# A change to a kernel

A Trainium2 kernel in raw Bass. Each change is traced through the code before it is run; then its result is given, and at the end why.

## The inputs

From the reference program:

~~~python
D_MODEL = 2048
BATCH = 1
SEQ = 256
DEPTH = 1
DEC_BATCH = 8
DEC_SEQ = 1
PAST_LEN = 2048
PAGE_SIZE = 128
D_MIX = D_MODEL
D_HGRN = D_MIX // 2
HGRN_DK = 128
HGRN_DV = 128
HGRN_HEADS = D_HGRN // HGRN_DV
D_FORGET = HGRN_HEADS * HGRN_DK
D_POOL = D_MIX - D_HGRN
POOL_WINDOWS = (2, 4, 8, 16)
N_POOL = len(POOL_WINDOWS)
D_PG = D_POOL // N_POOL
POOL_BUF = max(POOL_WINDOWS) - 1
D_IN = 2 * D_FORGET + 2 * D_HGRN + D_POOL
D_FF = -(-(8 * D_MODEL) // (3 * 256)) * 256
PLE_DIM = 256
CHUNK = 16
EPS = 1e-6
kernel_name = "hymba_hgrn2_multiscale_pool_decoder"
_drawn_inputs = setup_inputs
def setup_inputs(seed: int = 0) -> dict:
    key = jax.random.key(seed)
    ks = jax.random.split(key, 20)
    f32 = jnp.float32
    def nrm(k, shape, scale):
        return jax.random.normal(k, shape, f32) * scale
    def gain(k, shape):
        return 1.0 + 0.02 * jax.random.normal(k, shape, f32)
    return {
        'x_prompt': nrm(ks[0], (BATCH, SEQ, D_MODEL), 1.0),
        'x_sample': nrm(ks[1], (DEC_BATCH, DEC_SEQ, D_MODEL), 1.0),
        'state_hgrn': nrm(ks[2], (DEPTH, DEC_BATCH, HGRN_HEADS, HGRN_DK, HGRN_DV), 0.5),
        'state_pool': nrm(ks[3], (DEPTH, DEC_BATCH, POOL_BUF, D_POOL), 1.0),
        'p_prompt': nrm(ks[4], (DEPTH, BATCH, SEQ, PLE_DIM), 1.0),
        'p_sample': nrm(ks[5], (DEPTH, DEC_BATCH, DEC_SEQ, PLE_DIM), 1.0),
        'g_mix': gain(ks[6], (DEPTH, D_MODEL)),
        'w_in': nrm(ks[7], (DEPTH, D_MODEL, D_IN), D_MODEL ** -0.5),
        'lb_logits': nrm(ks[8], (DEPTH, D_FORGET), 0.5),
        'g_head': gain(ks[9], (DEPTH, HGRN_DV)),
        'w_pool': nrm(ks[10], (DEPTH, N_POOL, D_PG, D_PG), D_PG ** -0.5),
        'pool_scale': gain(ks[11], (DEPTH, D_POOL)),
        'w_out': nrm(ks[12], (DEPTH, D_MIX, D_MODEL), D_MIX ** -0.5),
        'g_ffn': gain(ks[13], (DEPTH, D_MODEL)),
        'w_gate_up': nrm(ks[14], (DEPTH, D_MODEL, 2 * D_FF), D_MODEL ** -0.5),
        'w_down': nrm(ks[15], (DEPTH, D_FF, D_MODEL), D_FF ** -0.5),
        'w_ple': nrm(ks[16], (DEPTH, PLE_DIM, D_MODEL), PLE_DIM ** -0.5),
        'g_ple': gain(ks[17], (DEPTH, D_MODEL)),
        'w_ple_gate': nrm(ks[18], (DEPTH, D_MODEL, D_MODEL), D_MODEL ** -0.5),
        'g_final': gain(ks[19], (D_MODEL,)),
    }
def setup_inputs(seed=0):
    import zlib
    import numpy as np
    out = dict(_drawn_inputs(seed))
    spreads = {}
    factors = {'g_head': 7.106, 'pool_scale': 5.444, 'g_ffn': 4.746, 'g_ple': 7.438, 'g_final': 2.91}
    for name, (base, spread) in spreads.items():
        noise = np.random.default_rng([zlib.crc32(name.encode()), seed]).standard_normal(out[name].shape)
        drawn = base * np.exp(spread * noise) if base else spread * noise
        out[name] = __import__('jax').numpy.asarray(drawn.astype(out[name].dtype))
    for name, factor in factors.items():
        out[name] = (out[name] * factor).astype(out[name].dtype)
    return out
~~~

## The kernel

This version passes the check below. Parts that the changes do not touch are left out, as marked.

~~~python
from contextlib import ExitStack
import numpy as np
import concourse.bass as bass
from concourse import mybir
ALU = mybir.AluOpType
ACT = mybir.ActivationFunctionType
F32 = mybir.dt.float32
F16 = mybir.dt.float16
U8 = mybir.dt.uint8
P = 128
D = 2048
KT = D // P
SEQ = 256
NSAMP = 8
TOK = SEQ + NSAMP
HEADS = 8
DK = 128
PAIRS = HEADS // 2
# ... lines 19 to 24 left out
EPS = 1e-6
LEVELS = 8
# ... lines 27 to 32 left out
WSCALE = 1024.0
NSCALE = 8.0
HSCALE = 0.25
C_N = 1.0 / (WSCALE * NSCALE)
C_FFN = C_N
# ... lines 38 to 43 stand in the diff
for _name, _n in VEC_ROWS:
    VEC_AT[_name] = (sum(n for _, n in VEC_ROWS[:len(VEC_AT)]), _n)
NVEC = sum(n for _, n in VEC_ROWS)
class Stage:
    def __init__(self, prev, groups, bpg, closed=False, vstep=None, after_pad=False, dmas=1):
# ... lines 49 to 93 left out
SIG_FFN = 6 * TPG
SIG_GATE = SIG_FFN + 2 * S_FFN.groups
IN_COLS = (0, 2, 4, 1, 3, 5, 8, 9, 6, 7)
IN_KIND = ("q", "f", "v", "q", "f", "v", "u", "u", "g", "g")
IN_HALF = (0, 0, 0, 1, 1, 1, 0, 1, 0, 1)
# ... lines 99 to 106 stand in the diff
for _b in range(IN_BLOCKS):
    for _c in range(QUADS):
        _r = _b - QUAD_AT[_c]
        if _r == 0:
            JOBS += [(f"dg_{_c}_{a}", "dve") for a in range(2)]
        elif _r in range(2, 16, 2):
            JOBS += [(f"lv_{_c}_{_r // 2 - 1}", "dve")]
        elif _r in (9, 11):
            JOBS += [(f"vt_{2 * _c + (_r - 9) // 2}", "act")]
        elif _r == 16:
            JOBS += [(f"cr_{_c}", "act")]
        elif _r in (18, 19):
            JOBS += [(f"ks_{2 * _c + _r - 18}", "act")]
        elif _r in (20, 21):
            JOBS += [(f"o_{2 * _c + _r - 20}", "act")]
        elif _r == 22:
            JOBS += [(f"sf_{_c}", "act")]
    for _p in range(PAIRS):
# ... lines 125 to 133 stand in the diff
    if _b in U_LAST_AT:
        JOBS += [(f"ut_{U_LAST_AT.index(_b)}", "act")]
    if _b == OSS_AT:
        JOBS += [("oss", "dve")]
    if _b in O_NORM_AT:
        JOBS += [(f"ot_{O_NORM_AT.index(_b)}", "dve")]
JOBS += [(f"xt_{k}", "act") for k in range(KT // 2)]
JOBS += [(f"ot_{j}", "dve") for j in range(2, PAIRS)]
JOBS += [(f"xt_{k}", "act") for k in range(KT // 2, KT)]
# ... lines 143 to 146 left out
JOB = {name: n for n, (name, _) in enumerate(JOBS)}
JOB_BANKS = 4
MASKS = P + (LEVELS - 1) * (P // 2)
def job_value(name):
    return JOB[name] + 1
def drained_value(n):
    return sum(e == JOBS[n][1] for _, e in JOBS[:n + 1])
def drain_of(name):
    return JOBS[JOB[name]][1], drained_value(JOB[name])
def build(nc, io):
    with ExitStack() as ctx:
        def sb(name, shape, dt=F32):
            return ctx.enter_context(nc.sbuf_tensor(name, shape, dt))
        def sem(name):
            return ctx.enter_context(nc.semaphore(name))
# ... lines 162 to 165 left out
        mix = sb("mix", [P, KT * TOK])
        xe = sb("xe", [P, 3 * D])
        big = sb("big", [P, 6 * HEADS * TOK])
        hid = sb("hid", [P, KT * TOK])
# ... lines 170 to 179 left out
        q_all, f_all, k_all, v_all, sg_all, u_all = (part(n) for n in range(6))
# ... lines 181 to 187 left out
        ple_smp = big[0:NSAMP, 3 * D + 2 * PLE:3 * D + 3 * PLE]
# ... lines 189 to 191 left out
        e_sq, e_ssq = mix[:, 0:TOK], mix[:, TOK:2 * TOK]
        y_tok = big[:, 0:2 * D].rearrange("p (a d) -> p a d", a=2)
        y_smp = big[0:NSAMP, 2 * D:3 * D]
        pd_hi = big[:, 0:HEADS * TOK // 2].bitcast(F16).rearrange("p (k t) -> p k t", t=TOK)
        pd_lo = big[:, HEADS * TOK // 2:HEADS * TOK].bitcast(F16).rearrange("p (k t) -> p k t", t=TOK)
# ... lines 197 to 204 stand in the diff
        u_last = hid[0:POOL_BUF + NSAMP, 3136:4160]
# ... lines 206 to 211 stand in the diff
        a32 = sb("a32", [P, 2, TOK])
        tg32 = sb("tg32", [P, 2, TOK])
        ident = sb("ident", [P, P])
        ones = sb("ones", [P, P])
        ident16 = sb("ident16", [P, P], F16)
        masks = sb("masks", [P, MASKS], U8)
        rcnt = sb("rcnt", [P, 4, 16])
        win_sel = sb("win_sel", [NSAMP * POOL_BUF, 4, NSAMP])
# ... lines 220 to 228 left out
        rt = sb("rt", [P, HEADS * 2])
        ss_o = sb("ss_o", [P, HEADS, 2])
        rs_o = sb("rs_o", [P, HEADS, 2])
        o_smp = sb("o_smp", [P, HEADS, NSAMP])
        o_sq = sb("o_sq", [P, HEADS, NSAMP])
        o_ms = sb("o_ms", [P, HEADS, NSAMP])
# ... lines 235 to 240 left out
        wrk = ctx.enter_context(nc.psum_tensor("wrk", [P, JOB_BANKS, 512], F32))
        landed = [sem(f"landed{s}") for s in range(RAW_SLOTS)]
        hi_done, lo_done, used = sem("hi_done"), sem("lo_done"), sem("used")
        acc_done, acc_free = sem("acc_done"), sem("acc_free")
        gate_ready = sem("gate_ready")
        job_done = sem("job_done")
        drained = {"act": sem("drained_act"), "dve": sem("drained_dve")}
        x_in = [sem("x_in0"), sem("x_in1"), sem("x_in_smp")]
        id_in, c_in, v_in, p_in, buf_in = sem("id_in"), sem("c_in"), sem("v_in"), sem("p_in"), sem("buf_in")
        state_in = [sem("state_in0"), sem("state_in1")]
        state_out = [sem("state_out0"), sem("state_out1")]
        stored, buf_stored = sem("stored"), sem("buf_stored")
# ... lines 253 to 258 stand in the diff
        mix_tmp, mix_hi, mix_ready = sem("mix_tmp"), sem("mix_hi"), sem("mix_ready")
        chain = sem("chain")
        esum_ready, hsq_ready, diag_ready = sem("esum_ready"), sem("hsq_ready"), sem("diag_ready")
        out_chain, ffn_chain, down_chain, gate_chain = (sem(n) for n in ("out_chain", "ffn_chain", "down_chain", "gate_chain"))
        e_rstd, e_ready, osq_ready, kv4_ready, xn_bc, rs_final = sem("e_rstd"), sem("e_ready"), sem("osq_ready"), sem("kv4_ready"), sem("xn_bc"), sem("rs_final")
        y_scaled = sem("y_scaled")
        rs0_ready, xn_act = sem("rs0_ready"), sem("xn_act")
        ff_ready, hg_ready, xn_o = sem("ff_ready"), sem("hg_ready"), sem("xn_o")
# ... lines 267 to 269 left out
        def y_out(eng, k, scaled):
            name = f"yt_{k}"
            eng.wait_ge(job_done, job_value(name))
# ... lines 273 to 275 left out
            scaled(y_smp[:, cols], ps[0:NSAMP, SEQ:SEQ + P], rs[0:NSAMP, 2:3] if k >= Y_EARLY else 1.0).then_inc(drained[JOBS[JOB[name]][1]], 1)
# ... lines 277 to 279 left out
        def rows(ap):
# ... lines 281 to 286 left out
        def _(sp):
# ... lines 288 to 309 left out
            sp.dma_start(x_tok[:, 1, :], io["x_prompt"][0, P:SEQ, :]).then_inc(x_in[1], 16)
# ... lines 311 to 331 left out
            for c in range(2):
                if c == 0:
                    sp.wait_ge(y_scaled, 3)
                else:
                    sp.wait_ge(drained["dve"], drain_of(f"yt_{KT - 2}")[1])
                    sp.wait_ge(drained["act"], drain_of(f"yt_{KT - 1}")[1])
# ... lines 338 to 344 left out
            sp.wait_ge(state_out[0], 16 * PAIRS)
            sp.wait_ge(state_out[1], 16 * PAIRS)
        @block.gpsimd
        def _(pool):
# ... lines 349 to 370 left out
                last = nc.gpsimd.memset(win[n][:, :, 0:WPAD], 0.0)
            last.then_inc(zero_ready, 1)
            for p in range(PAIRS):
                for h in (2 * p, 2 * p + 1):
                    pool.wait_ge(drained["dve"], drain_of(f"ou_{p}_3")[1])
# ... lines 376 to 383 stand in the diff
                    pool.wait_ge(job_done, job_value("sb"))
                    nc.gpsimd.memset(kv_wide[1], 0.0).then_inc(zero_ready, 1)
            pool.wait_ge(drained["act"], drain_of("ut_1")[1])
            pool.dma_start(io["new_pool_prompt"][0, 0, :, :], u_last[0:POOL_BUF, :]).then_inc(buf_stored, 16)
            pool.dma_start(io["new_pool_sample"][0, :, POOL_BUF - 1, :], u_last[POOL_BUF:, :]).then_inc(buf_stored, 16)
        @block.scalar
        def _(act):
# ... lines 391 to 415 left out
            def wait_job(name):
                act.wait_ge(job_done, job_value(name))
# ... lines 418 to 426 left out
            act.wait_ge(mean_ready, 1)
            nc.scalar.activation(rs[:], rs[:], ACT.Sqrt).then_inc(rstd_ready, 1)
            act.wait_ge(rs0_ready, 1)
            nc.scalar.activation(xn_tok[:, 1, :], x_tok[:, 1, :], ACT.Copy, scale=rs[:, 1:2]).then_inc(xn_act, 1)
# ... lines 431 to 438 left out
            nc.scalar.activation(lbt[:, 1, :], lbt[:, 0, :], ACT.Exp).then_inc(rstd_ready, 1)
# ... lines 440 to 448 left out
            def quad_part(c, r):
                if r in (9, 11):
                    name = f"vt_{2 * c + (r - 9) // 2}"
                    wait_job(name)
                    nc.scalar.activation(v_tok[:, r - 9:r - 7], wrk[:, JOB[name] % JOB_BANKS, :]
                                         .rearrange("p (h a v) -> p h a v", h=2, a=2), ACT.Copy).then_inc(drained["act"], 1)
                elif r == 16:
                    wait_job(f"cr_{c}")
                    nc.scalar.activation(scores[:, 2], wrk[:, JOB[f"cr_{c}"] % JOB_BANKS, :]
                                         .rearrange("p (h t) -> p h t", h=4), ACT.Copy).then_inc(drained["act"], 1)
                elif r in (18, 19):
                    name = f"ks_{2 * c + r - 18}"
                    wait_job(name)
                    nc.scalar.activation(k_end_tok[:, 2 * r - 36:2 * r - 34], wrk[:, JOB[name] % JOB_BANKS, :]
                                         .rearrange("p (h a v) -> p h a v", h=2, a=2), ACT.Copy).then_inc(drained["act"], 1)
                elif r in (20, 21):
                    p = 2 * c + r - 20
                    wait_job(f"o_{p}")
                    if p:
                        act.wait_ge(drained["act"], drain_of(f"o_{p - 1}")[1])
# ... lines 469 to 473 left out
                    nc.scalar.activation(o_tok[:, 2 * p:2 * p + 2], o_ps, ACT.Copy).then_inc(drained["act"], 1)
                elif r == 22:
# ... lines 476 to 478 left out
                    nc.scalar.activation(s_final[:], wrk[:, JOB[f"sf_{c}"] % JOB_BANKS, :]
                                         .rearrange("p (h v) -> p h v", h=4), ACT.Copy).then_inc(drained["act"], 1)
                    act.wait_ge(drained["act"], drain_of(f"sf_{c}")[1])
                    act.dma_start(io["new_hgrn_prompt"][0, 0, 4 * c:4 * c + 4].rearrange("h d v -> d h v"), s_final[:])\
                        .then_inc(sf_out, 16)
# ... lines 484 to 494 stand in the diff
                    .then_inc(drained["act"], 1)
            def mix_high(j):
                act.wait_ge(mix_tmp, j + 1)
                nc.scalar.activation(m_hi[:, 2 * j:2 * j + 2, 0:SEQ], (a32, tg32)[j % 2][:, :, 0:SEQ], ACT.Copy)\
                    .then_inc(mix_hi, 1)
            for b in range(IN_BLOCKS):
# ... lines 501 to 508 left out
                for p in range(PAIRS):
                    sample_part(p, b - SAMPLE_AT[p])
                if b in U_LAST_AT:
                    n = U_LAST_AT.index(b)
                    wait_job(f"ut_{n}")
                    nc.scalar.activation(u_last[:, n * 512:(n + 1) * 512],
                                         wrk[0:POOL_BUF + NSAMP, JOB[f"ut_{n}"] % JOB_BANKS, :], ACT.Copy)\
                        .then_inc(drained["act"], 1)
                if b == 70:
                    act.wait_ge(pool_ready, len(WINDOWS))
# ... lines 519 to 528 stand in the diff
                for b in (2 * j, 2 * j + 1):
                    split(S_OUT, 0, b)
                for n in range(TPG):
                    wait_tile(act, S_POOL, 0, n, j)
# ... lines 533 to 538 stand in the diff
            for j in range(2, PAIRS):
                mix_high(j)
            for k in range(KT // 2, KT):
                x_tile(k)
            def square_h(i):
# ... lines 544 to 552 left out
            for j in range(4):
# ... lines 554 to 558 left out
                if j == 0:
                    act.wait_ge(mean_ready, 4)
                    nc.scalar.activation(rs[:], rs[:], ACT.Sqrt).then_inc(rstd_ready, 1)
                for k in ((), range(0, 2), range(2, 6), range(6, KT))[j]:
                    act.wait_ge(xn_ready, 2 + k + 1)
                    nc.scalar.activation(n_hi[:, k, :], ntmp(k), ACT.Copy).then_inc(n_hi_ready, 1)
# ... lines 565 to 567 left out
            act.wait_ge(mean_ready, 5)
            nc.scalar.activation(rstd_bc, rstd_bc, ACT.Sqrt).then_inc(rstd_ready, 1)
# ... lines 570 to 584 left out
            act.wait_ge(mean_ready, 6)
            nc.scalar.activation(rs[:], rs[:], ACT.Sqrt).then_inc(rstd_ready, 1)
            act.wait_ge(rs_final, 1)
            act.wait_ge(drained["dve"], drain_of(f"yt_{Y_EARLY - 2}")[1])
            act.wait_ge(drained["act"], drain_of(f"yt_{Y_EARLY - 1}")[1])
# ... lines 590 to 593 left out
        def _(dve):
            links = [0]
            stt, ts, tt = nc.vector.scalar_tensor_tensor, nc.vector.tensor_scalar, nc.vector.tensor_tensor
            def link(ins):
                if isinstance(ins, str):
                    dve.wait_ge(drained["dve"], drain_of(ins)[1])
                    return
                links[0] += 1
                ins.then_inc(chain, 1)
                dve.wait_ge(chain, links[0])
            def split(st, i, j):
                dve.wait_ge(hi_done, st.block(i, j) + 1)
                stt(lo[:, st.hl_slot(j), :], raw[:, st.raw_slot(j), :], WSCALE, hi[:, st.hl_slot(j), :],
                    ALU.mult, ALU.subtract).then_inc(lo_done, 1)
# ... lines 608 to 616 left out
            def wait_job(name):
                dve.wait_ge(job_done, job_value(name))
            def newton(r, v, tmp):
                link(stt(tmp, r, -0.5, r, ALU.mult, ALU.mult))
                link(tt(tmp, tmp, v, ALU.mult))
                return stt(r, tmp, 1.5, r, ALU.add, ALU.mult)
# ... lines 623 to 633 left out
            def drain(ins, name):
                ins.then_inc(drained["dve"], 1)
                return name
            def bank(name):
                return wrk[:, JOB[name] % JOB_BANKS, :]
# ... lines 639 to 644 left out
            newton(rs[:], ss[:], rt[:, 0:3]).then_inc(rs0_ready, 1)
# ... lines 646 to 648 left out
            ts(xn_smp, x_smp, rs[0:NSAMP, 2:3], None, ALU.mult).then_inc(xn_ready, 1)
            ts(xn_tok[:, 0, :], x_tok[:, 0, :], rs[:, 0:1], None, ALU.mult).then_inc(xn_ready, 1)
            wait_job("vec")
            drain(nc.vector.tensor_copy(vec[:], bank("vec")[:, 0:NVEC]), "vec")
            dve.wait_ge(drained["dve"], 1)
# ... lines 654 to 660 left out
            tt(lbt[:, 0, :], v("lb_logits"), v("lb_logits"), ALU.subtract).then_inc(const_ready, 1)
            dve.wait_ge(const_ready, 2)
            split(S_IN, 0, 0)
            for k in range(KT):
# ... lines 665 to 667 left out
                drain(stt(n_lo[:, k, :], bank(f"n1_{k}")[:, 0:TOK], gm8[:, k:k + 1], n_hi[:, k, :],
                          ALU.mult, ALU.subtract), f"n1_{k}")
            dve.wait_ge(rstd_ready, 2)
# ... lines 671 to 678 left out
            for k in range(2):
                wait_job(f"pt_{k}")
                link(ts(pt_hi[:, k, :], bank(f"pt_{k}")[:, 0:TOK], NSCALE, None, ALU.mult))
                drain(stt(pt_lo[:, k, :], bank(f"pt_{k}")[:, 0:TOK], NSCALE, pt_hi[:, k, :],
# ... lines 683 to 687 left out
            def evict_in(i):
# ... lines 689 to 691 left out
                for n in range(TPG):
# ... lines 693 to 698 left out
                    else:
                        dst, scale = (q_all, C_N * QSCALE) if IN_KIND[i] == "q" else (sg_all, C_N)
                        stt(dst[:, k, :], acc[:, n, 0:TOK], scale, gate_t[:, n, :], ALU.mult, ALU.mult).then_inc(acc_free, 1)
            def halves(x, l):
                return x.rearrange("p h (n s k) -> p h n s k", s=2, k=1 << l)
            def level(c, l):
                hs, size = slice(4 * c, 4 * c + 4), 1 << l
                q, k, f = (halves(x[:, hs, 0:SEQ], l) for x in (q_all, k_all, f_all))
                shape = [P, 4, SEQ // (2 * size), size]
                wait_job(f"lv_{c}_{l}" if l < LEVELS - 1 else f"cr_{c}")
                dve.wait_ge(tot_ready, 7 * c + l)
                if l < LEVELS - 1:
                    tt(q[:, :, :, 1], q[:, :, :, 1], f[:, :, :, 0, 0:1].to_broadcast(shape), ALU.mult).then_inc(lev_ready, 1)
                tt(k[:, :, :, 0], k[:, :, :, 0], f[:, :, :, 1, 0:1].to_broadcast(shape), ALU.mult).then_inc(lev_ready, 1)
            def level_total(c, l):
                f = halves(f_all[:, 4 * c:4 * c + 4, 0:SEQ], l)
                dve.wait_ge(lev_ready, 16 * c + 2 * l + 3)
                tt(f[:, :, :, 0, 0], f[:, :, :, 0, 0], f[:, :, :, 1, 0], ALU.mult).then_inc(tot_ready, 1)
            def pair_states(p, bs):
                for h in range(2):
                    dve.wait_ge(state_in[h], 16 * (p + 1))
                for bb in bs:
                    name = f"ou_{p}_{bb}"
                    wait_job(name)
                    for n in range(4):
                        h, b = n // 2, 4 * (n % 2) + bb
                        s = state[:, h, b, :]
                        last = stt(s, s, f_all[:, 2 * p + h, SEQ + b:SEQ + b + 1], bank(name)[:, n * P:(n + 1) * P],
                                   ALU.mult, ALU.add)
                    drain(last, name)
            def sample_halves(c):
# ... lines 730 to 735 stand in the diff
                link(nc.vector.tensor_copy(wide[1][:, :, :, 0:4:2], src[1]))
                tt(wide[0][:, :, :, 2:4], src[0], wide[0][:, :, :, 0:2], ALU.subtract)
                tt(wide[1][:, :, :, 1:4:2], src[1], wide[1][:, :, :, 0:4:2], ALU.subtract).then_inc(kv4_ready, 1)
            def take_diagonal(c):
                if c:
# ... lines 741 to 743 left out
                for a in range(2):
                    wait_job(f"dg_{c}_{a}")
                    drain(nc.vector.copy_predicated(scores[:, a], masks[:, 0:P].unsqueeze(1).to_broadcast([P, 4, P]),
                                                    bank(f"dg_{c}_{a}").rearrange("p (h t) -> p h t", h=4)), f"dg_{c}_{a}")
            def take_scores(c, l):
                name = f"lv_{c}_{l}"
                dve.wait_ge(drained["dve"], drain_of(f"lv_{c}_{l - 1}" if l else f"dg_{c}_1")[1])
                at = scores[:, 0:2].rearrange("p a h t -> p (a h) t")
                if l == LEVELS - 2:
                    drain(nc.vector.tensor_copy(at[0:64, :, 64:P], bank(name)[0:64, :].rearrange("p (a k) -> p a k", a=8)),
# ... lines 754 to 758 left out
                drain(nc.vector.copy_predicated(
# ... lines 760 to 762 left out
            def quad_update(c, r):
                if r == 0:
                    wait_job(f"dg_{c}_1")
                    q = q_all[:, 4 * c:4 * c + 4, 0:SEQ]
                    tt(q, q, f_all[:, 4 * c:4 * c + 4, 0:SEQ], ALU.mult).then_inc(lev_ready, 1)
                elif r in range(2, 18, 2):
                    level(c, r // 2 - 1)
            def quad_rest(c, r):
                if r == 1:
                    take_diagonal(c)
                elif r in range(2, 16, 2):
                    level_total(c, r // 2 - 1)
                elif r in range(3, 17, 2):
                    take_scores(c, (r - 3) // 2)
# ... lines 777 to 786 stand in the diff
                    dve.wait_ge(pool_ready, g)
                wait_job(f"ut_{g // 2}")
                dst = win[0]
                nc.vector.tensor_copy(dst[:, :, WPAD:WPAD + 1], u[:, :, 0:1])
                link(tt(dst[:, :, WPAD + 1:], u[:, :, 1:SEQ], u[:, :, 0:SEQ - 1], ALU.add))
                m, n = 2, 1
                while m < w:
                    last, dst = dst, win[n % 2]
                    link(tt(dst[:, :, WPAD:], last[:, :, WPAD:], last[:, :, WPAD - m:WPAD - m + SEQ], ALU.add))
                    m, n = 2 * m, n + 1
                link(stt(dst[:, :, WPAD:WPAD + 16], dst[:, :, WPAD:WPAD + 16], float(w),
                         rcnt[:, g, :].unsqueeze(1).to_broadcast([P, 2, 16]), ALU.mult, ALU.mult))
                stt(u, dst[:, :, WPAD:], 1.0 / w, u, ALU.mult, ALU.subtract).then_inc(pool_ready, 1)
# ... lines 800 to 808 left out
            def o_normalised(h):
                for a in range(2):
                    ts(o_tok[:, h, a, :], o_tok[:, h, a, :], rs_o[:, h, a:a + 1], None, ALU.mult).then_inc(xn_o, 1)
            def mix_part(j):
                wait_job(f"ot_{j}")
                if j >= 2:
                    dve.wait_ge(drained["dve"], drain_of(f"ot_{j - 2}")[1])
                stt((a32, tg32)[j % 2][:, :, 0:SEQ], bank(f"ot_{j}").rearrange("p (h t) -> p h t", h=2), gh8[:, 0:1],
                    sg_all[:, 2 * j:2 * j + 2, 0:SEQ], ALU.mult, ALU.mult).then_inc(mix_tmp, 1)
            def mix_low(j, done):
                dve.wait_ge(mix_hi, done)
                dve.wait_ge(mix_tmp, j + 1)
                drain(tt(m_lo[:, 2 * j:2 * j + 2, 0:SEQ], (a32, tg32)[j % 2][:, :, 0:SEQ],
                         m_hi[:, 2 * j:2 * j + 2, 0:SEQ], ALU.subtract), f"ot_{j}")
            for b in range(IN_BLOCKS):
# ... lines 824 to 829 left out
                elif b + AHEAD < IN_BLOCKS + S_POOL.bpg:
                    split(S_POOL, 0, b + AHEAD - IN_BLOCKS)
                for c in range(QUADS):
                    quad_rest(c, b - QUAD_AT[c])
                for p in range(PAIRS):
                    sample_rest(p, b - SAMPLE_AT[p])
                if b in (24, 48):
                    sample_halves(b // 24 - 1)
# ... lines 838 to 868 stand in the diff
                    wait_job(f"sf_{QUADS - 1}")
                    mix_low(O_NORM_AT.index(b - 1), O_NORM_AT.index(b - 1) + 1)
            for j in range(2):
                for b in (2 * j, 2 * j + 1):
                    split(S_OUT, 0, b)
                for n in range(TPG):
                    k = TPG * j + n
# ... lines 876 to 882 stand in the diff
            for j in range(2, PAIRS):
                mix_part(j)
            for j in range(2, PAIRS):
                mix_low(j, HEADS + j + 1)
            dve.wait_ge(drained["dve"], drain_of(f"ot_{PAIRS - 1}")[1])
            dve.wait_ge(drained["act"], drain_of(f"xt_{KT - 1}")[1])
            nc.vector.memset(h_ssq, 0.0).then_inc(out_chain, TPG)
            def evac_out(i):
                for n in range(TPG):
                    wait_tile(dve, S_OUT, i, n)
                    h = tile_of(h_all, i, n)
                    stt(h, acc[:, n, 0:TOK], C_N, h, ALU.mult, ALU.add).then_inc(acc_free, 1)
                for n in range(TPG):
                    dve.wait_ge(hsq_ready, i * TPG + (n + 1))
                    dve.wait_ge(out_chain, i * TPG + (TPG + n))
                    tt(h_ssq, h_ssq, gate_t[:, n, :], ALU.add).then_inc(out_chain, 1)
# ... lines 899 to 903 left out
            wait_job("hs")
            token_rstd("hs", 5).then_inc(xn_bc, 1)
# ... lines 906 to 908 left out
            ts(diag_smp, ident[0:NSAMP, 0:NSAMP], rs[0:NSAMP, 2:3], None, ALU.mult).then_inc(diag_ready, 1)
            split(S_FFN, 0, 1)
            wait_job("hb")
            for k in range(KT + 2):
                if k < KT:
# ... lines 914 to 919 left out
                    if k == KT - 1:
                        dve.wait_ge(xn_ready, 2 + KT)
                        drain(nc.vector.memset(e_ssq, 0.0), "hb")
                if k >= 2:
                    dve.wait_ge(n_hi_ready, KT + k - 1)
                    tt(n_lo[:, k - 2, :], ntmp(k - 2), n_hi[:, k - 2, :], ALU.subtract).then_inc(n_ready, 1)
            def evac_ffn(i):
                for n in range(2):
                    dve.wait_ge(gate_ready, i * 2 + (SIG_FFN + n + 1))
                    stt(tg32[:, n, :], acc[:, n, 0:TOK], C_FFN, gate_t[:, n, :], ALU.mult, ALU.mult).then_inc(acc_free, 1)
                dve.wait_ge(acc_free, S_FFN.tile(i, 2))
                for n in range(2):
                    wait_tile(dve, S_FFN, i, 2 + n)
                    stt(a32[:, n, :], acc[:, 2 + n, 0:TOK], C_FFN, tg32[:, n, :], ALU.mult, ALU.mult).then_inc(acc_free, 1)
                dve.wait_ge(acc_free, S_FFN.tile(i, 4))
                fh = ff_hi[:, bass.ds(i * 2, 2), :]
                ts(fh, a32[:], 1.0, None, ALU.mult).then_inc(ffn_chain, 1)
                dve.wait_ge(ffn_chain, i + 1)
                tt(ff_lo[:, bass.ds(i * 2, 2), :], a32[:], fh, ALU.subtract).then_inc(ff_ready, 1)
            def square_e(i):
                e = tile_of(e_all, i, 0) if isinstance(i, int) else e_all[:, bass.ds(i, 1)].rearrange("p a t -> p (a t)")
                tt(e_sq, e, e, ALU.mult).then_inc(esum_ready, 1)
                dve.wait_ge(esum_ready, i * 2 + 1)
                tt(e_ssq, e_ssq, e_sq, ALU.add).then_inc(esum_ready, 1)
# ... lines 944 to 956 left out
            def evac_down(i):
                for n in range(TPG):
                    wait_tile(dve, S_DOWN, i, n)
                    h, nh = tile_of(h_all, i, n), tile_of(n_hi, i, n)
                    stt(h, acc[:, n, 0:TOK], C_FF, h, ALU.mult, ALU.add).then_inc(acc_free, 1)
                    dve.wait_ge(acc_free, S_DOWN.tile(i, n) + 1)
                    ts(nh, h, HSCALE, None, ALU.mult).then_inc(down_chain, 1)
                    dve.wait_ge(down_chain, i * TPG + (n + 1))
                    stt(tile_of(n_lo, i, n), h, HSCALE, nh, ALU.mult, ALU.subtract).then_inc(n_ready, 1)
# ... lines 966 to 1009 left out
            dve.wait_ge(drained["act"], drain_of(f"yt_{Y_EARLY - 1}")[1])
            dve.wait_ge(drained["dve"], drain_of(f"yt_{Y_EARLY - 2}")[1])
            ts(y_smp[:, 0:Y_EARLY * P], y_smp[:, 0:Y_EARLY * P], rs[0:NSAMP, 2:3], None, ALU.mult).then_inc(y_scaled, 1)
            ts(y_tok[:, 0, 0:Y_EARLY * P], y_tok[:, 0, 0:Y_EARLY * P], rs[:, 0:1], None, ALU.mult).then_inc(y_scaled, 1)
            y_part(range(Y_EARLY, KT, 2))
        @block.tensor
        def _(pe):
            mm = nc.tensor.matmul
# ... lines 1018 to 1050 left out
            def job(name):
                n = JOB[name]
                if n >= JOB_BANKS:
                    pe.wait_ge(drained[JOBS[n - JOB_BANKS][1]], drained_value(n - JOB_BANKS))
# ... lines 1055 to 1061 left out
            nc.tensor.transpose(job("vec")[:, 0:NVEC], vec_rows, ident[0:NVEC, 0:NVEC]).then_inc(job_done, 1)
            pe.wait_ge(xn_ready, 2)
            pe.wait_ge(xn_act, 1)
            def n_transposes(c):
                for k in range(4 * c, 4 * c + 4):
                    tokens_to_features(job(f"n1_{k}"), xn_tok, xn_smp, k).then_inc(job_done, 1)
            n_transposes(0)
            def first_jobs(j):
                if j < 3:
                    n_transposes(j + 1)
                if j == 3:
                    pe.wait_ge(p_in, 32)
                    for k in range(2):
                        tokens_to_features(job(f"pt_{k}"), ple_tok, ple_smp, k).then_inc(job_done, 1)
                pe.wait_ge(drained["dve"], drain_of(f"n1_{2 * j + 1}")[1])
            stream(S_IN, 0, n_hi, n_lo, ready=first_jobs)
            def sample_kv(p):
                pe.wait_ge(kv4_ready, p // 2 + 1)
                out = job(f"kv_{p}").bitcast(F16)
                for n in range(8):
# ... lines 1082 to 1085 left out
                    if n == 7:
                        last.then_inc(job_done, 1)
                    yield
            def prompt_v(p):
                out = job(f"vt_{p}")
                for n in range(4):
                    last = nc.tensor.transpose(out[:, n * P:(n + 1) * P],
                                               v_all[:, 2 * p + n // 2, (n % 2) * P:(n % 2 + 1) * P], ident[:])
# ... lines 1094 to 1110 stand in the diff
                    out = job(f"dg_{c}_{a}")
                    for h in range(4):
                        s = slice(a * P, (a + 1) * P)
                        last = mm(out[:, h * P:(h + 1) * P], k_all[:, 4 * c + h, s], q_all[:, 4 * c + h, s],
                                  start=True, stop=True)
                        if h == 3:
                            last.then_inc(job_done, 1)
                        yield
            def level_scores(c, l):
                out = job(f"lv_{c}_{l}")
                pe.wait_ge(lev_ready, 16 * c + 1 + 2 * l)
                for a in range(2):
# ... lines 1123 to 1134 stand in the diff
            def cross_scores(c):
                out = job(f"cr_{c}")
                pe.wait_ge(lev_ready, 16 * c + 15)
                for h in range(4):
                    last = mm(out[:, h * P:(h + 1) * P], k_all[:, 4 * c + h, 0:P], q_all[:, 4 * c + h, P:SEQ],
                              start=True, stop=True)
                    if h == 3:
                        last.then_inc(job_done, 1)
                    yield
            def end_keys(p):
                out = job(f"ks_{p}")
                pe.wait_ge(lev_ready, 16 * (p // 2) + 16)
                for n in range(4):
                    last = nc.tensor.transpose(out[:, n * P:(n + 1) * P],
                                               k_all[:, 2 * p + n // 2, (n % 2) * P:(n % 2 + 1) * P], ident[:])
                    if n == 3:
                        last.then_inc(job_done, 1)
                    yield
            def pair_out(p):
                c = p // 2
                out = job(f"o_{p}")
                pe.wait_ge(drained["dve"], drain_of(f"lv_{c}_{LEVELS - 2}")[1])
                pe.wait_ge(drained["act"], drain_of(f"cr_{c}")[1])
                for h in range(2):
# ... lines 1159 to 1165 left out
                    if h == 1:
                        last.then_inc(job_done, 1)
                    yield
            def end_states(c):
                out = job(f"sf_{c}")
                pe.wait_ge(drained["act"], drain_of(f"ks_{2 * c + 1}")[1])
                for h in range(4):
# ... lines 1173 to 1175 left out
                    if h == 3:
                        last.then_inc(job_done, 1)
                    yield
            def quad_jobs(c, r):
# ... lines 1180 to 1185 left out
                elif r == 16:
                    yield from cross_scores(c)
                elif r in (18, 19):
                    yield from end_keys(2 * c + r - 18)
                elif r in (20, 21):
                    yield from pair_out(2 * c + r - 20)
                elif r == 22:
                    yield from end_states(c)
# ... lines 1194 to 1211 stand in the diff
                out = job("sb")
                for k in range(8):
                    last = mm(out[:, k * NSAMP:(k + 1) * NSAMP], buf_tok[:, k * P:(k + 1) * P], win_sel[:, k // 2, :],
                              start=True, stop=True)
                    if k == 7:
                        last.then_inc(job_done, 1)
                    yield
            def last_u(n):
                pe.wait_ge(acc_free, (7 + n) * TPG)
                out = job(f"ut_{n}")
                for k in range(4):
                    last = nc.tensor.transpose(out[0:POOL_BUF + NSAMP, k * P:(k + 1) * P],
                                               u_all[:, 4 * n + k, SEQ - POOL_BUF:TOK], ident[:])
                    if k == 3:
                        last.then_inc(job_done, 1)
                    yield
            def sample_sums():
                out = job("oss")
                pe.wait_ge(osq_ready, 1)
                mm(out[:, 0:64], ones[:], o_sq[:].rearrange("p h b -> p (h b)"), start=True, stop=True).then_inc(job_done, 1)
                yield
            def o_features(j):
                out = job(f"ot_{j}")
                pe.wait_ge(xn_o, 4 * (j + 1))
                for n in range(4):
                    last = nc.tensor.transpose(out[:, n * P:(n + 1) * P], o_tok[:, 2 * j + n // 2, n % 2, :], ident[:])
                    if n == 3:
                        last.then_inc(job_done, 1)
                    yield
            def x_features(ks):
                for k in ks:
                    tokens_to_features(job(f"xt_{k}"), x_tok, x_smp, k).then_inc(job_done, 1)
# ... lines 1244 to 1262 left out
            for k in range(KT // 2):
                tokens_to_features(job(f"xt_{k}"), x_tok, x_smp, k).then_inc(job_done, 1)
            def out_ready(j):
                if j == 0:
                    pe.wait_ge(acc_free, S_POOL.t_end)
                if j == 4:
                    pe.wait_ge(drained["dve"], drain_of(f"ot_{PAIRS - 1}")[1])
# ... lines 1270 to 1281 left out
            def token_sums(name, summed, value):
# ... lines 1283 to 1287 left out
                last.then_inc(job_done, 1)
# ... lines 1289 to 1324 left out
def _constants():
    s, t = np.arange(P)[:, None], np.arange(P)[None, :]
    masks = [s == t]
    for l in range(LEVELS - 1):
        right = t[:, (t[0] >> l) % 2 == 1]
# ... lines 1330 to 1354 left out
~~~

## The check

Each version is built for the chip and then run in the instruction-level simulator with its race detector on. The run must end, and the outputs must be finite and agree with the reference within bounds. A version can fail by a data race, a semaphore race, a deadlock, NaN or inf, wrong values, a read of memory that it has not written, or a refusal by the build. The simulator fills memory that was never written with NaN and refuses most reads of bytes that still belong to an earlier tile. The race detector takes semaphore waits and drains, with what follows from them, as order. Queue order serves between TensorE's matmuls and transposes, except in the row-tile case below; on another engine it does not order a compute instruction's write after an earlier compute instruction's read, whatever the distance. It also counts as data races, when nothing orders them, two engines on one PSUM bank and 32-partition quadrant, reads included; two matmuls from different row tiles of one tiling mode into one bank and quadrant; and two Pool instructions in which different Q7 cores both read or both write the same 16 partitions, the cores being counted from each operand's start partition. A wait on an engine's compute instruction covers its earlier compute instructions. Most reads of SBUF or PSUM bytes last written under another tensor's name are refused, padding included.

## Change 1, to the kernel above

~~~diff
--- before.py
+++ after.py
@@ -38,6 +38,7 @@
 C_FF = 1.0 / WSCALE
 C_H = 1.0 / (WSCALE * HSCALE)
 QSCALE = DK ** -0.5
+Q_UP = 64.0
 VEC_ROWS = (("g_mix", KT), ("g_ffn", KT), ("g_ple", KT), ("g_final", KT),
             ("pool_scale", 8), ("lb_logits", 8), ("g_head", 1))
 VEC_AT = {}
@@ -99,8 +100,9 @@
 IN_GATED = (0, 1, 3, 4, 8, 9)
 IN_BLOCKS = S_IN.b_end
 QUAD_AT = (17, 41)
-SAMPLE_AT = (26, 36, 50, 62)
-BUF_AT, U_LAST_AT, OSS_AT, O_NORM_AT = 44, (57, 65), 70, (75, 77)
+SAMPLE_AT = (26, 38, 50, 61)
+BUF_AT, U_LAST_AT, OSS_AT, O_NORM_AT = 44, (57, 65), 74, (73, 75)
+WINDOW_AT = (58, 60, 66, 68)
 JOBS = [("vec", "dve")]
 JOBS += [(f"n1_{k}", "dve") for k in range(KT)]
 JOBS += [(f"pt_{k}", "dve") for k in range(2)]
@@ -125,9 +127,9 @@
         _r = _b - SAMPLE_AT[_p]
         if _r == 0:
             JOBS += [(f"kv_{_p}", "act")]
-        elif _r in (2, 4):
-            JOBS += [(f"ou_{_p}_{_r - 2 + j}", "dve") for j in range(2)]
-        elif _r == 6:
+        elif _r == 2:
+            JOBS += [(f"ou_{_p}_{j}", "dve") for j in range(4)]
+        elif _r == 9:
             JOBS += [(f"os_{_p}", "dve")]
     if _b == BUF_AT:
         JOBS += [("sb", "dve")]
@@ -197,8 +199,7 @@
         scores = mix[:, 0:1536].rearrange("p (a h t) -> p a h t", a=3, h=4)
         k_end_tok = mix[:, 1536:2560].rearrange("p (h a d) -> p h a d", h=4, a=2)
         v_tok = mix[:, 2560:3584].rearrange("p (h a v) -> p h a v", h=4, a=2)
-        kv_smp = [hid[:, 512 * n:512 * n + 512].bitcast(F16).rearrange("p (s h j d) -> p s h j d", s=2, h=2, j=2)
-                  for n in range(2)]
+        kv_smp = hid[:, 0:512].bitcast(F16).rearrange("p (s h j d) -> p s h j d", s=2, h=2, j=2)
         buf_tok = hid[0:NSAMP * POOL_BUF, 1024:2048]
         WPAD = 16
         win = [hid[:, 2048 + 544 * n:2592 + 544 * n].rearrange("p (h t) -> p h t", h=2) for n in range(2)]
@@ -206,6 +207,10 @@
         kv_wide = [hid[:, n:n + 1024].bitcast(F16).rearrange("p (s c r) -> p s c r", s=2, r=32) for n in (3136, 1024)]
         sb_sum = sb("sb_sum", [P, 8, NSAMP])
         state = sb("state", [P, 2, NSAMP, P])
+        s16 = sb("s16", [P, 2, NSAMP, P], F16)
+        s_hi = (s16[:, 0], hid[:, 512:1024].bitcast(F16).rearrange("p (b v) -> p b v", b=NSAMP))
+        s_lo = (s16[:, 1], mix[:, 3584:4096].bitcast(F16).rearrange("p (b v) -> p b v", b=NSAMP))
+        q16 = sb("q16", [P, HEADS, NSAMP, 2], F16)
         s_final = sb("s_final", [P, 4, P])
         o_tok = sb("o_tok", [P, HEADS, 2, P])
         gate_t = sb("gate_t", [P, TPG, TOK])
@@ -253,6 +258,7 @@
         const_ready = sem("const_ready")
         sq_ready, mean_ready, rstd_ready, xn_ready = sem("sq_ready"), sem("mean_ready"), sem("rstd_ready"), sem("xn_ready")
         n_hi_ready, n_ready = sem("n_hi_ready"), sem("n_ready")
+        q16_ready, s_hi_ready, s_lo_ready = sem("q16_ready"), sem("s_hi_ready"), sem("s_lo_ready")
         lev_ready, tot_ready, zero_ready = sem("lev_ready"), sem("tot_ready"), sem("zero_ready")
         sf_out = sem("sf_out")
         pool_ready, pd_hi_ready, pd_ready = sem("pool_ready"), sem("pd_hi_ready"), sem("pd_ready")
@@ -376,8 +382,8 @@
                     pool.dma_start(io["new_hgrn_sample"][0, :, h, :, :].rearrange("b d v -> d b v"),
                                    state[:, h % 2, :, :]).then_inc(state_out[h % 2], 16)
                 if p + 1 < PAIRS:
-                    pool.wait_ge(job_done, job_value(f"os_{p}"))
                     for h in (2 * p + 2, 2 * p + 3):
+                        pool.wait_ge(s_lo_ready, h - 1)
                         pool.wait_ge(state_out[h % 2], 16 * (p + 1))
                         load_state(h)
                 if p == 1:
@@ -484,11 +490,17 @@
             def sample_part(p, r):
                 if r == 0:
                     wait_job(f"kv_{p}")
-                    if p >= 2:
-                        wait_job(f"ou_{p - 2}_3")
-                    nc.scalar.activation(kv_smp[p % 2], wrk[:, JOB[f"kv_{p}"] % JOB_BANKS, :].bitcast(F16)
+                    if p:
+                        wait_job(f"ou_{p - 1}_3")
+                    nc.scalar.activation(kv_smp, wrk[:, JOB[f"kv_{p}"] % JOB_BANKS, :].bitcast(F16)
                                          .rearrange("p (s h j d) -> p s h j d", s=2, h=2, j=2), ACT.Copy)\
                         .then_inc(drained["act"], 1)
+                elif r in (5, 6):
+                    h = 2 * p + r - 5
+                    act.wait_ge(drained["dve"], drain_of(f"ou_{p}_3")[1])
+                    if p:
+                        wait_job(f"os_{p - 1}")
+                    nc.scalar.activation(s_hi[h % 2], state[:, h % 2], ACT.Copy).then_inc(s_hi_ready, 1)
             def x_tile(k):
                 wait_job(f"xt_{k}")
                 nc.scalar.activation(h_all[:, k, :], wrk[:, JOB[f"xt_{k}"] % JOB_BANKS, 0:TOK], ACT.Copy)\
@@ -519,10 +531,9 @@
                     act.wait_ge(pd_ready, 1)
                     wait_job(f"os_{PAIRS - 1}")
                     nc.scalar.activation(pd_hi, pd_all, ACT.Copy, scale=NSCALE).then_inc(pd_hi_ready, 1)
-                if b == 72:
-                    act.wait_ge(mean_ready, 3)
+                if b == 65:
+                    act.wait_ge(mean_ready, 2)
                     nc.scalar.activation(rs_o[:], rs_o[:], ACT.Sqrt).then_inc(rstd_ready, 1)
-                    nc.scalar.activation(o_sq[:], o_sq[:], ACT.Sqrt).then_inc(rstd_ready, 1)
                 if b in O_NORM_AT:
                     mix_high(O_NORM_AT.index(b))
             for j in range(2):
@@ -533,6 +544,8 @@
                     k = TPG * j + n
                     nc.scalar.activation(m_hi[:, 8 + k, :], acc[:, n, 0:TOK], ACT.Copy, scale=ps8[:, k:k + 1])\
                         .then_inc(mix_hi, 1)
+            act.wait_ge(mean_ready, 3)
+            nc.scalar.activation(o_sq[:], o_sq[:], ACT.Sqrt).then_inc(rstd_ready, 1)
             act.wait_ge(buf_stored, 16 * 3)
             for k in range(KT // 2):
                 x_tile(k)
@@ -730,6 +743,9 @@
                 hs, wide = slice(4 * c, 4 * c + 4), kv_wide[c]
                 dve.wait_ge(acc_free, TPG * (3 * c + 3))
                 dve.wait_ge(zero_ready, c + 1)
+                q_s = q_all[:, hs, SEQ:TOK]
+                link(ts(q16[:, hs, :, 0], q_s, Q_UP, None, ALU.mult))
+                stt(q16[:, hs, :, 1], q_s, Q_UP, q16[:, hs, :, 0], ALU.mult, ALU.subtract).then_inc(q16_ready, 1)
                 src = [x[:, hs, SEQ:TOK].unsqueeze(3).to_broadcast([P, 4, NSAMP, 2]) for x in (k_all, v_all)]
                 wide = [wide[:, n].rearrange("p (h b) r -> p h b r", h=4) for n in range(2)]
                 nc.vector.tensor_copy(wide[0][:, :, :, 0:2], src[0])
@@ -777,10 +793,16 @@
             def sample_rest(p, r):
                 if r in (2, 4):
                     pair_states(p, (r - 2, r - 1))
-                elif r == 6:
+                elif r in (6, 7):
+                    h = 2 * p + r - 6
+                    dve.wait_ge(s_hi_ready, h + 1)
+                    tt(s_lo[h % 2], state[:, h % 2], s_hi[h % 2], ALU.subtract).then_inc(s_lo_ready, 1)
+                elif r == 9:
                     wait_job(f"os_{p}")
-                    drain(nc.vector.tensor_copy(o_smp[:, 2 * p:2 * p + 2, :],
-                                                bank(f"os_{p}")[:, 0:16].rearrange("p (h b) -> p h b", h=2)), f"os_{p}")
+                    parts = bank(f"os_{p}")[:, 0:4 * NSAMP].rearrange("p (h b s) -> p h b s", h=2, s=2)
+                    hs = slice(2 * p, 2 * p + 2)
+                    link(nc.vector.tensor_copy(o_smp[:, hs, :], parts[:, :, :, 1]))
+                    drain(tt(o_smp[:, hs, :], o_smp[:, hs, :], parts[:, :, :, 0], ALU.add), f"os_{p}")
             def window(g):
                 w, u = WINDOWS[g], u_all[:, 2 * g:2 * g + 2, 0:SEQ]
                 if g:
@@ -838,31 +860,31 @@
                 if b == BUF_AT:
                     wait_job("sb")
                     drain(nc.vector.tensor_copy(sb_sum[:].rearrange("p k b -> p (k b)"), bank("sb")[:, 0:64]), "sb")
-                if b in (58, 60, 66, 67):
-                    window((58, 60, 66, 67).index(b))
+                if b in WINDOW_AT:
+                    window(WINDOW_AT.index(b))
                 if b == 65:
                     sample_windows()
-                if b == 69:
-                    dve.wait_ge(drained["dve"], drain_of(f"os_{PAIRS - 1}")[1])
-                    tt(o_sq[:], o_smp[:], o_smp[:], ALU.mult).then_inc(osq_ready, 1)
+                if b == 64:
                     dve.wait_ge(drained["act"], drain_of(f"o_{PAIRS - 1}")[1])
                     link(ts(ss_o[:], ss_o[:], 1.0 / P, EPS, ALU.mult, ALU.add))
                     nc.vector.reciprocal(rs_o[:], ss_o[:]).then_inc(mean_ready, 1)
-                if b == OSS_AT + 1:
-                    wait_job("oss")
-                    link(drain(ts(o_ms[:], bank("oss")[:, 0:64].rearrange("p (h b) -> p h b", b=NSAMP), 1.0 / P, EPS,
-                                  ALU.mult, ALU.add), "oss"))
-                    nc.vector.reciprocal(o_sq[:], o_ms[:]).then_inc(mean_ready, 1)
+                if b == 67:
+                    dve.wait_ge(rstd_ready, 3)
+                    link(newton(rs_o[:], ss_o[:], rt[:].rearrange("p (h a) -> p h a", a=2)))
+                if b == 72:
                     dve.wait_ge(pd_hi_ready, 1)
                     stt(pd_lo, pd_all, NSCALE, pd_hi, ALU.mult, ALU.subtract).then_inc(pd_ready, 1)
-                if b == 73:
-                    dve.wait_ge(rstd_ready, 4)
-                    link(newton(rs_o[:], ss_o[:], rt[:].rearrange("p (h a) -> p h a", a=2)))
-                    link(newton(o_sq[:], o_ms[:], sb_sum[:]))
-                    tt(o_smp[:], o_smp[:], o_sq[:], ALU.mult).then_inc(osq_ready, 1)
-                if 73 <= b < 77:
-                    o_normalised(2 * (b - 73))
-                    o_normalised(2 * (b - 73) + 1)
+                    dve.wait_ge(drained["dve"], drain_of(f"os_{PAIRS - 1}")[1])
+                    tt(o_sq[:], o_smp[:], o_smp[:], ALU.mult).then_inc(osq_ready, 1)
+                if b == OSS_AT:
+                    wait_job("oss")
+                    link(drain(ts(o_ms[:], bank("oss")[:, 0:64].rearrange("p (h b) -> p h b", b=NSAMP), 1.0 / P,
+                                  EPS * Q_UP * Q_UP, ALU.mult, ALU.add), "oss"))
+                    nc.vector.reciprocal(o_sq[:], o_ms[:]).then_inc(mean_ready, 1)
+                if b in (67, 69, 70, 71):
+                    h = 2 * (67, 69, 70, 71).index(b)
+                    o_normalised(h)
+                    o_normalised(h + 1)
                 if b in O_NORM_AT:
                     mix_part(O_NORM_AT.index(b))
                 if b - 1 in O_NORM_AT:
@@ -876,7 +898,9 @@
                     dve.wait_ge(mix_hi, k + 3)
                     stt(m_lo[:, 8 + k, :], acc[:, n, 0:TOK], ps8[:, k:k + 1], m_hi[:, 8 + k, :],
                         ALU.mult, ALU.subtract).then_inc(acc_free, 1)
-            dve.wait_ge(osq_ready, 2)
+            dve.wait_ge(rstd_ready, 4)
+            link(newton(o_sq[:], o_ms[:], sb_sum[:]))
+            link(tt(o_smp[:], o_smp[:], o_sq[:], ALU.mult))
             link(stt(o_smp[:], o_smp[:], gh8[:, 0:1], sg_all[:, :, SEQ:TOK], ALU.mult, ALU.mult))
             link(nc.vector.tensor_copy(m_hi[:, 0:HEADS, SEQ:TOK], o_smp[:]))
             tt(m_lo[:, 0:HEADS, SEQ:TOK], o_smp[:], m_hi[:, 0:HEADS, SEQ:TOK], ALU.subtract).then_inc(mix_ready, 1)
@@ -1094,17 +1118,15 @@
                     if n == 3:
                         last.then_inc(job_done, 1)
                     yield
-            def outer(p, bs):
-                if bs[0] == 0:
-                    pe.wait_ge(drained["act"], drain_of(f"kv_{p}")[1])
-                for bb in bs:
+            def outer(p):
+                pe.wait_ge(drained["act"], drain_of(f"kv_{p}")[1])
+                for bb in range(4):
                     out = job(f"ou_{p}_{bb}")
                     rows = slice(32 * bb, 32 * bb + 4)
                     for n in range(4):
-                        kv = kv_smp[p % 2][rows, :, n // 2, n % 2, :]
-                        last = mm(out[:, n * P:(n + 1) * P], kv[:, 0], kv[:, 1], start=True, stop=True)
+                        last = mm(out[:, n * P:(n + 1) * P], kv_smp[rows, 0, n // 2, n % 2, :],
+                                  kv_smp[rows, 1, n // 2, n % 2, :], start=True, stop=True)
                     last.then_inc(job_done, 1)
-                    yield
             def diagonal(c):
                 pe.wait_ge(acc_free, TPG * (3 * c + 2))
                 for a in range(2):
@@ -1123,12 +1145,9 @@
                     for h in range(4):
                         at, n = a * P, 4 * a + h
                         k, q = k_all[:, 4 * c + h, at:at + P], q_all[:, 4 * c + h, at:at + P]
-                        if l == LEVELS - 2:
-                            last = mm(out[0:64, n * 64:(n + 1) * 64], k[:, 0:64], q[:, 64:P], start=True, stop=True)
-                        else:
-                            right = q.rearrange("p (n s k) -> p n s k", s=2, k=1 << l)[:, :, 1]
-                            last = mm(out[:, n * 64:(n + 1) * 64].rearrange("p (n k) -> p n k", k=1 << l), k, right,
-                                      start=True, stop=True)
+                        right = q.rearrange("p (n s k) -> p n s k", s=2, k=1 << l)[:, :, 1]
+                        last = mm(out[:, n * 64:(n + 1) * 64].rearrange("p (n k) -> p n k", k=1 << l), k, right,
+                                  start=True, stop=True)
                         if n == 7:
                             last.then_inc(job_done, 1)
                         yield
@@ -1194,18 +1213,20 @@
             def sample_jobs(p, r):
                 if r == 0:
                     yield from sample_kv(p)
-                elif r in (2, 4):
-                    yield from outer(p, (r - 2, r - 1))
-                elif r == 6:
+                elif r == 2:
+                    outer(p)
+                    yield
+                elif r == 9:
                     out = job(f"os_{p}")
-                    pe.wait_ge(drained["dve"], drain_of(f"ou_{p}_3")[1])
+                    pe.wait_ge(q16_ready, p // 2 + 1)
+                    pe.wait_ge(s_lo_ready, 2 * p + 2)
                     for n in range(2 * NSAMP):
                         h, b = n // NSAMP, n % NSAMP
-                        last = mm(out[:, n:n + 1], state[:, h, b, :], q_all[:, 2 * p + h, SEQ + b:SEQ + b + 1],
-                                  start=True, stop=True)
-                        if n == 2 * NSAMP - 1:
-                            last.then_inc(job_done, 1)
-                        yield
+                        mm(out[:, 2 * n:2 * n + 2], s_hi[h][:, b, :], q16[:, 2 * p + h, b, 0:2], start=True, stop=False)
+                        last = mm(out[:, 2 * n:2 * n + 1], s_lo[h][:, b, :], q16[:, 2 * p + h, b, 0:1],
+                                  start=False, stop=True)
+                    last.then_inc(job_done, 1)
+                    yield
             def buffer_sums():
                 pe.wait_ge(buf_in, 16)
                 pe.wait_ge(c_in, 16 * 3)
~~~

### Trace

1. The diff in order.
- `Q_UP = 64.0` is new.
- `SAMPLE_AT` goes to (26, 38, 50, 61). `OSS_AT`, `O_NORM_AT` and `WINDOW_AT` move.
- JOBS: all four `ou_{p}_*` are listed at r=2, and `os_p` at r=9.
- `kv_smp` becomes one buffer, `hid[:, 0:512]`. New: `s16`, `s_hi`, `s_lo`, `q16`, and semaphores `q16_ready`, `s_hi_ready`, `s_lo_ready`.
- Pool: the reload of `state` waits on `s_lo_ready`.
- ACT: the kv copy waits for `ou_{p-1}_3`; `s_hi` is made at r=5, 6; the Sqrt calls move.
- DVE: `q16` is made in `sample_halves`; `s_lo` at r=6, 7; `os` is drained at r=9 as a sum of two columns; the norm work moves.
- PE: `outer(p)` issues four jobs at once, the l=6 special case goes, and `os` becomes fp16 pairs.

2. `s_hi`/`s_lo` placement. `s_hi[1]` is `hid[:, 512:1024]`, the old second `kv_smp`, and ends where `buf_tok` starts at 1024. `s_lo[1]` is `mix[:, 3584:4096]`, after `v_tok` (ends 3584) and inside the 4224 columns of `mix`. Sizes: 8·128 fp16 = 2 KiB = 512 fp32 columns. They fit; other users of `mix` in the left-out lines cannot be judged.

3. The `os` matmuls. The high one writes columns 2n and 2n+1 with `start=True`, and the low one follows on column 2n with `start=False`. The Trainium skill's PSUM page says the start clears the bits of the whole bank and sets those of the written columns. Column 2n is therefore set when the low product arrives, and it adds. Earlier columns lose only bits, not data. The DVE sum of slots 1 and 0 gives (hi+lo)·q_hi + hi·q_lo, and `EPS * Q_UP * Q_UP` matches the 64-fold scale. This holds.

4. The single `kv_smp`. The copy for p waits for job `ou_{p-1}_3`, after which PE has finished every outer product of the previous pair. The WAR closes.

5. l=6 scores. PE now writes all 128 partitions with `right` at k=64, where n=1 gives columns 64:128 as before. DVE reads only `bank(name)[0:64, :]`, a subset. Equivalent.

6. Drain counts. `drained_value(n)` counts jobs of one engine in JOBS order, so a wait by name is right only if DVE drains in that same order. Does it still?
 Old list, p=0: block 28 `ou_0_0`, `ou_0_1`; block 29 (c=0, r=12) `lv_0_5`; block 30 `ou_0_2`, `ou_0_3`. New list: block 28 `ou_0_0..3`, then block 29 `lv_0_5`.
 DVE still has `if r in (2, 4): pair_states(p, (r - 2, r - 1))`, and in every block runs `quad_rest` for c before `sample_rest` for p. Block 28: `take_scores(0, 4)`, then `ou_0_0`, `ou_0_1`. Block 30: `quad_rest(0, 13)` is `take_scores(0, 5)`, draining `lv_0_5`; then `sample_rest(0, 4)` drains `ou_0_2`, `ou_0_3`.
 The old list agreed with this. The new one does not.

7. Numbers. Let V be the `drained_dve` count after `ou_0_1`. Listed: `ou_0_2` = V+1, `ou_0_3` = V+2, `lv_0_5` = V+3. Actual increments: `lv_0_5` makes V+1, `ou_0_2` makes V+2, `ou_0_3` makes V+3. A wait named `ou_0_3` is met when only `ou_0_2` is finished.

8. Who uses that wait? Pool: `pool.wait_ge(drained["dve"], drain_of(f"ou_{p}_3")[1])`, then `dma_start(... state[:, h % 2, :, :])`. That DMA reads batches 3 and 7 of `state`, which the four `stt` of `ou_0_3` write in place. Nothing in the printed Pool code between that wait and the DMA names a later DVE increment, though a few lines there are left out. ACT has the same at r=5: `act.wait_ge(drained["dve"], drain_of("ou_0_3")[1])`, then `activation(s_hi[0], state[:, 0])`; whether the left-out gate code of ACT orders it is not shown.

9. Does PE also reuse a bank too early? `cr_0` takes the bank of `ou_0_2` and waits V+1, met by `lv_0_5`. But it also waits `lev_ready` 15, given by `level(0, 6)` in block 31, later on DVE than both drains; a wait on an instruction covers earlier ones, so that place is ordered. `lv_0_6` takes the bank of `ou_0_1`, whose count is right.

10. Pair 1 (38). JOBS: block 40 `ou_1_0..3`, block 41 `dg_1_0`, `dg_1_1`, block 43 `lv_1_0`. DVE: block 40 `ou_1_0`, `ou_1_1`; block 42 `quad_rest(1, 1)` drains both `dg` jobs, then `ou_1_2`, `ou_1_3`. The count named `ou_1_3` is reached by `dg_1_1`, before either remaining update. `lv_1_0` takes the bank of `ou_1_2`, waits for a count met by `dg_1_0`, and for `lev_ready` 17, given in block 41. So PE may write this bank while DVE has still to read it: a second race, on PSUM.

11. Pair 2 (50): `ou_2_*` listed at 52, `lv_1_5` at 53, drained at 54 ahead of `ou_2_2`. It is shifted by one as in step 7. Pair 3 (61): after the four `ou_3_*` at 63 comes `ut_1`, an ACT job, then `os_3` at 70, so its DVE order agrees.

12. Could the wrong counts deadlock? Totals are unchanged. `lv_0_5`'s count V+3 is waited for by `take_scores(0, 6)` in block 32, after both drains. `dg_1_1`'s is waited for in block 44, after block 42. In block 53, `level(1, 5)` needs `lv_1_5`, whose bank needs `ou_2_0`, drained in block 52. No cycle appears. At the tail, `pd_hi` in block 70 waits for `os_3`, fed by `s_lo` in block 68 and `s_hi` in block 67; this also proceeds.

13. Weighing. The first fault is the unordered read of `state` after the shifted `ou_0_3` count, by Pool's DMA and probably by ACT; pair 1 adds the same over more batches and a PSUM bank. The missing order is fixed in the program, and the detector needs only its absence, so a data race is expected before any value comparison.

Verdict before the run: it fails with a data race (chance of passing: 4 in 100).

### Result

The version failed with a data race.

~~~text
RaceCondition: Single-core race (core 0)
READ(state) without proper synchronization with prior op WRITE(state) which is DVE instruction #135, but this READ is only synchronized with DVE instructions through #134. The current op is SDMA packets on SWDGE queue 0 (qPoolDynamic) engines 0,1,2,3,4,5,6,7,8,9,10,11,12,13,14,15 (#16 on engine 0).
Prior Instruction I-2332 : DVE TensorScalarPtr wait:S[job_done]>=33 out=[dt.float32@state_set+384:[[2048, 128], [1, 128]]] in=[dt.float32@state_set+384:[[2048, 128], [1, 128]], dt.float32@big_set+2371:[[12672, 128], [1, 1]], dt.float32@wrk_set:[[2048, 128], [1, 128]]] op0=AluOpType.mult reverse0=False op1=AluOpType.add reverse1=False apply_transpose=False is_tensor_scalar_addr=False is_scalar_tensor_tensor=True is_tensor_tensor_scan=False negate_second_output=False 
Current Instruction I-705 :  PL DMACopy wait:S[drained_dve]>=30 out=[dt.float32@out_new_hgrn_sample_dram_set:[[128, 128], [131072, 8], [1, 128]]] in=[dt.float32@state_set:[[2048, 128], [128, 8], [1, 128]]] queue=qPoolDynamic mode=Copy oob_is_err=True cce_op=AluOpType.bypass single_packet=False ant_dge_precooked=False  update:S[state_out0]+=16
~~~

## Trying a fix

Steps 6 to 8 found it: drained_dve>=30 is ou_0_3's listed count, yet lv_0_5 and ou_0_2 reach it before #135, ou_0_3's first write at state+384. DVE must drain in JOBS order. Two more slips: os_1 precedes lv_1_2, and oss precedes ot_0, whose own link then deadlocks.

~~~diff
--- before.py
+++ after.py
@@ -792,11 +792,11 @@
                     take_scores(c, (r - 3) // 2)
             def sample_rest(p, r):
-                if r in (2, 4):
-                    pair_states(p, (r - 2, r - 1))
+                if r == 2:
+                    pair_states(p, range(4))
                 elif r in (6, 7):
                     h = 2 * p + r - 6
                     dve.wait_ge(s_hi_ready, h + 1)
                     tt(s_lo[h % 2], state[:, h % 2], s_hi[h % 2], ALU.subtract).then_inc(s_lo_ready, 1)
-                elif r == 9:
+                elif r == 10:
                     wait_job(f"os_{p}")
                     parts = bank(f"os_{p}")[:, 0:4 * NSAMP].rearrange("p (h b s) -> p h b s", h=2, s=2)
@@ -877,5 +877,5 @@
                     dve.wait_ge(drained["dve"], drain_of(f"os_{PAIRS - 1}")[1])
                     tt(o_sq[:], o_smp[:], o_smp[:], ALU.mult).then_inc(osq_ready, 1)
-                if b == OSS_AT:
+                if b == OSS_AT + 1:
                     wait_job("oss")
                     link(drain(ts(o_ms[:], bank("oss")[:, 0:64].rearrange("p (h b) -> p h b", b=NSAMP), 1.0 / P,
~~~

All four ou drains now precede lv_0_5, dg_1_0 and lv_1_5; os_1 follows lv_1_2 in block 48; ot_0 drains in block 74 and oss in 75, before ot_1 in 76. PE keeps its job order, and the four ou jobs take distinct banks, so waiting for all in one block should not close a cycle. os_3, drained in block 71, still precedes its use in 72. Left-out overlays of mix and hid remain the risk. Chance of passing: 80 in 100.

The patched version deadlocked.

~~~text
DeadlockException: Deadlock detected!
simulate(): machine quiescent with 44 timeline(s) still parked — deadlock:
  core 0 I-1126: parked on SemWait { wait: SyncWait { sync_type: semaphore, id: 107, ant_name: Some("acc_done"), wait_mode: sem_ge_imm, wait_value: Some(23), wait_reg: None }, receive_overhead_ns: 8 }
  core 0 I-1128: parked on DeviceAcquire { device: Engine { engine: Activation, component: WAIT_STAGE }, role: OTHER, parts: DeviceParts { mask: 65535, mode: 0 } }
  core 0 I-1130: parked on DeviceAcquire { device: Engine { engine: Activation, component: WAIT_STAGE }, role: OTHER, parts: DeviceParts { mask: 65535, mode: 0 } }
  core 0 I-1132: parked on DeviceAcquire { device: Engine { engine: Activation, component: WAIT_STAGE }, role: OTHER, parts: DeviceParts { mask: 65535, mode: 0 } }
[cut]
~~~

### A second try, on top of the first

The reported race is gone; a deadlock it hid shows. acc_done 23 is tile 1 of group 7, whose last block is 63, so ACT waits for PE there; the message is cut before PE and DVE. The new PE work in block 47 is os_1, which needs s_lo_ready 4. DVE gives that at r=7, block 45, after its split. Left-out eviction or split code may hold DVE there until group 5 ends. In the first kernel, PE's last block of a group took DVE's level results from quad_update, before that split. So both s_lo halves come by block 44, as a precaution. Pair 3 likely crosses the boundary of group 7: ou_3 in block 63 needs ACT's kv_3 of block 61, and later sf_1. Starting at 62 puts ou_3 after that group.

~~~diff
--- before.py
+++ after.py
@@ -101,5 +101,5 @@
 IN_BLOCKS = S_IN.b_end
 QUAD_AT = (17, 41)
-SAMPLE_AT = (26, 38, 50, 61)
+SAMPLE_AT = (26, 38, 50, 62)
 BUF_AT, U_LAST_AT, OSS_AT, O_NORM_AT = 44, (57, 65), 74, (73, 75)
 WINDOW_AT = (58, 60, 66, 68)
@@ -794,8 +794,8 @@
                 if r == 2:
                     pair_states(p, range(4))
-                elif r in (6, 7):
-                    h = 2 * p + r - 6
-                    dve.wait_ge(s_hi_ready, h + 1)
-                    tt(s_lo[h % 2], state[:, h % 2], s_hi[h % 2], ALU.subtract).then_inc(s_lo_ready, 1)
+                elif r == 6:
+                    for h in (2 * p, 2 * p + 1):
+                        dve.wait_ge(s_hi_ready, h + 1)
+                        tt(s_lo[h % 2], state[:, h % 2], s_hi[h % 2], ALU.subtract).then_inc(s_lo_ready, 1)
                 elif r == 10:
                     wait_job(f"os_{p}")
~~~

s_lo_ready 4 now comes in block 44, on s_hi from ACT's blocks 43 and 44, so os_1 in block 47 need not wait for DVE's block 45. For pair 3, ou_3 runs in 64, s_lo in 68, os_3 on PE in 71 and its drain in 72, still before o_sq and ot_0. JOBS order and totals stay matched. The left-out eviction code is only inferred, and a later race or value fault may still be hidden. Chance of passing: 57 in 100.

The patched version passed the check.

The check passed, which confirms the combined patch; it was not run on a chip. It cures the order fault by draining in `JOBS` order, keeps the change, makes both `s_lo` halves of a pair at `r == 6`, and starts pair 3 a block later. No hunk was tested alone. The second try guessed at left-out eviction and split code, so "before that split" is likely, not shown: the calls of `quad_update` and `evict_in` are not printed.

## Why change 1 failed

Two rules decide the case. `drained_value(n)` counts one engine's jobs in `JOBS` order, so a wait by name covers its job only if the engine drains that job no later than its place in the list. The kernel before kept to this by listing the `ou` jobs in two pairs, as DVE drained them.

The second run adds the other rule: an engine runs its instructions in order, so a wait deadlocks when its producer stands behind a wait for later work of the waiter. The old `ou_3` jobs stood in blocks 64 and 66, after the end of group 7 in block 63. The change moved them to block 63, where `ou_3_3` takes the bank of `sf_1`, which ACT drains in that block after its wait for the tiles of group 7. The order of ACT's calls rests on left-out lines, and the message is cut before PE and DVE, so this cycle is inferred.

A chip could be harmed by the race too: the Trainium skill's overview calls unsynchronised access by independent engines a real hazard, and old values could reach `new_hgrn_sample`. Whether timing would expose it was not run.

The trace in hindsight. The trace's verdict was right. Step 6 decided it, and steps 7 and 8 followed it to the reported pair. One clause of step 8 is false: it says that a few lines between Pool's wait and its DMA are left out. The wait is line 375 and the diff's hunk begins at line 376 with the `dma_start`, so nothing stands between them.

Step 12 is false where it finds no cycle. In the failing version `JOBS` lists `ot_0` (block 73) before `oss` (block 74), but in block 74 DVE reaches `oss` first. Its `link(drain(..., "oss"))` waits for a count that includes `ot_0`, which `mix_low` drains later on the same engine, so DVE would wait for itself. Step 12 also let `ou_3` in block 63 pass, and the second run deadlocked in that group.

The trace passed over one more inversion: block 47 lists `lv_1_2` before `os_1`, while DVE drained `os_1` in block 47 and `lv_1_2` in block 48. The patched version drains both in block 48, in the listed order.

The result settles step 8 for Pool's DMA. The ACT read there and the PSUM race of step 10 were not reported; both rest partly on left-out lines. The job order of step 10 recounts correctly. The patched version has neither that shift nor pair 2's: the `ou_1` jobs drain in block 40, before the `dg` drains of block 42, and the `ou_2` jobs in block 52, before `lv_1_5` in block 54.

To carry over. When a change regroups a job list from which semaphore counts are computed, write out the consumer's real increment order beside the list and compare them around each moved job, since a late drain lets another job's increment meet its wait. Then follow each new or moved wait back through the engines, past the end of every group, to see that its producer does not wait for later work of the waiter.
